# A change to a kernel

A Trainium2 kernel in raw Bass. Each change is traced through the code before it is run; then its result is given, and at the end why.

## The inputs

From the reference program:

~~~python
D_MODEL = 1024
BATCH = 1
SEQ = 1024
DEPTH = 1
PLE_DIM = 256
ATTN_HEADS = 16
HEAD_DIM = 64
ATTN_WIDTH = ATTN_HEADS * HEAD_DIM
POOL_WINDOWS = (2, 4, 8, 16)
N_POOL_GROUPS = len(POOL_WINDOWS)
POOL_GROUP_DIM = 256
POOL_WIDTH = N_POOL_GROUPS * POOL_GROUP_DIM
MIX_WIDTH = ATTN_WIDTH + POOL_WIDTH
Q_BLOCK = 128
EPS = 1e-6
SPLIT_SIZES = (ATTN_WIDTH, ATTN_WIDTH, ATTN_WIDTH, ATTN_WIDTH, ATTN_HEADS, POOL_WIDTH, POOL_WIDTH)
IN_COLS = sum(SPLIT_SIZES)
SPLIT_POINTS = tuple(int(v) for v in np.cumsum(SPLIT_SIZES)[:-1])
kernel_name = "hymba_fox_pool_hybrid"
_drawn_inputs = setup_inputs
def setup_inputs(seed: int = 0) -> dict:
    key = jax.random.key(seed)
    ks = jax.random.split(key, 12)
    f32 = jnp.float32
    x = jax.random.normal(ks[0], (BATCH, SEQ, D_MODEL), f32)
    p = jax.random.normal(ks[1], (DEPTH, BATCH, SEQ, PLE_DIM), f32)
    norm_pre = 1.0 + 0.05 * jax.random.normal(ks[2], (DEPTH, D_MODEL), f32)
    norm_post = 1.0 + 0.05 * jax.random.normal(ks[3], (DEPTH, D_MODEL), f32)
    w_in = jax.random.normal(ks[4], (DEPTH, D_MODEL, IN_COLS), f32) * D_MODEL ** -0.5
    b_f = 3.0 + 0.5 * jax.random.normal(ks[5], (DEPTH, ATTN_HEADS), f32)
    w_pool = jax.random.normal(ks[6], (DEPTH, N_POOL_GROUPS, POOL_GROUP_DIM, POOL_GROUP_DIM), f32) * POOL_GROUP_DIM ** -0.5
    pool_scale = 1.0 + 0.1 * jax.random.normal(ks[7], (DEPTH, POOL_WIDTH), f32)
    w_out = jax.random.normal(ks[8], (DEPTH, MIX_WIDTH, D_MODEL), f32) * MIX_WIDTH ** -0.5
    w_pg = jax.random.normal(ks[9], (DEPTH, D_MODEL, D_MODEL), f32) * D_MODEL ** -0.5
    w_pe = jax.random.normal(ks[10], (DEPTH, PLE_DIM, D_MODEL), f32) * (0.5 * PLE_DIM ** -0.5)
    return {"x": x, "p": p, "norm_pre": norm_pre, "norm_post": norm_post,
            "w_in": w_in, "b_f": b_f, "w_pool": w_pool, "pool_scale": pool_scale,
            "w_out": w_out, "w_pg": w_pg, "w_pe": w_pe}
def setup_inputs(seed=0):
    import zlib
    import numpy as np
    out = dict(_drawn_inputs(seed))
    spreads = {}
    factors = {}
    for name, (base, spread) in spreads.items():
        noise = np.random.default_rng([zlib.crc32(name.encode()), seed]).standard_normal(out[name].shape)
        drawn = base * np.exp(spread * noise) if base else spread * noise
        out[name] = __import__('jax').numpy.asarray(drawn.astype(out[name].dtype))
    for name, factor in factors.items():
        out[name] = (out[name] * factor).astype(out[name].dtype)
    return out
~~~

## The kernel

This version passes the check below. Parts that the changes do not touch are left out, as marked.

~~~python
from contextlib import ExitStack
import concourse.bass as bass
from concourse import mybir
F32 = mybir.dt.float32
F32R = mybir.dt.float32r
BF16 = mybir.dt.bfloat16
ACT = mybir.ActivationFunctionType
ALU = mybir.AluOpType
P = 128
D = 1024
S = 1024
KB = D // P
TB = S // P
HALF = 512
HEADS = 16
DH = 64
PAIRS = HEADS // 2
WINDOWS = (2, 4, 8, 16)
GROUPS = len(WINDOWS)
PAD = max(WINDOWS)
PLE = 256
PB = PLE // P
EPS = 1e-6
SCALE = DH ** -0.5
MASKED = -1e30
COL_Q, COL_K, COL_V, COL_Z = 0, D, 2 * D, 3 * D
COL_F = 4 * D
COL_U = COL_F + HEADS
COL_ZP = COL_U + D
JOB_PAIR = GROUPS
JOB_OUT_POOL = JOB_PAIR + PAIRS
JOB_OUT_ATTN = JOB_OUT_POOL + KB // 4
JOB_PG = JOB_OUT_ATTN + KB // 4
def first_half(job):
    return 2 + 8 * job
TILES = 2 * TB
STEPS = TILES + 3
QUADS = {}
# ... lines 39 to 41 left out
NQUADS = 2 + len(QUADS)
PLAN = [2, 2, 2, 1, 1, 1, 2, 2, 2, 2, 1, 2, 1, 1, 2, 2, 2, 2, 2]
PLAN_LATE = [1, 2, 2, 2, 1, 1, 2, 2, 2, 2, 1, 2, 1, 1, 2, 2, 2, 2, 2]
for _plan in (PLAN, PLAN_LATE):
    assert len(_plan) == STEPS and sum(_plan) == 4 * 2 * (KB // 2)
def quad_first(n):
    return (n - 2, 1) in QUADS
def pieces(plan, n):
    at = sum(plan[:n])
    return [(i // 8, i // 4 % 2, 2 * (i % 4)) for i in range(at, at + plan[n])]
FIRST_UNITS = ((0, 0), (1, 0), (0, 1), (1, 1))
def mix_blocks(n):
    at = 4 * (n + 1)
    return [divmod(i, KB) for i in range(at, min(at + 4, 2 * KB))]
def quad_blocks(n, q):
    return range(4 * q, min(4 * q + 4, n % TB + 1))
def hymba_kernel(nc, x, p, norm_pre, norm_post, w_in, b_f, w_pool, pool_scale, w_out, w_pg, w_pe, ramp, out):
    with ExitStack() as ctx:
        def sem(name):
            return ctx.enter_context(nc.semaphore(name))
        def psum(name, shape):
            return ctx.enter_context(nc.psum_tensor(name, shape, F32))
# ... lines 64 to 66 left out
        def at(name, shape, dt, offset):
            n = 2 if dt == BF16 else 4
            for d in shape[1:]:
                n *= d
            n = (n + 31) // 32 * 32
            assert offset + n <= end, (name, offset + n, end)
            return nc.alloc_sbuf_tensor_at(name, shape, dt, offset=offset), offset + n
        def sb(name, shape, dt=F32):
            t, place[0] = at(name, shape, dt, place[0])
            return t
# ... lines 77 to 79 left out
        w_raw = sb("w_raw", [P, 2, KB, P])
        w_h = sb("w_h", [P, 2, KB, P], F32R)
        w_l = sb("w_l", [P, 2, KB, P], F32R)
        gate = sb("gate", [P, 2, S])
        vT = sb("vT", [P, S])
        ident = sb("ident", [P, P])
        ident_b = sb("ident_b", [P, P], BF16)
        mask_b = sb("mask_b", [P, P], BF16)
        ones = sb("ones", [P, P])
        gpost = sb("gpost", [P, KB])
        pscale = sb("pscale", [P, KB])
        ramp_sb = sb("ramp_sb", [P, GROUPS, PAD])
        bf_sb = sb("bf_sb", [HEADS, 1])
        ssq = sb("ssq", [P, TB])
        rms = sb("rms", [P, TB])
        rinv = sb("rinv", [P, TB])
        eps_sb = sb("eps_sb", [P, 1])
        wait_sb = sb("wait_sb", [P, 1])
        wait_act = sb("wait_act", [P, 1])
        wait_pool = sb("wait_pool", [P, 2])
        neg_max = sb("neg_max", [P, 3])
        den = sb("den", [P, 3])
        rden = sb("rden", [P, 3])
        pv_tmp = sb("pv_tmp", [P, 2, 2 * P])
        pe_raw = sb("pe_raw", [P, 2, PB, P])
        pe_h = sb("pe_h", [P, 2, PB, P], F32R)
        pe_l = sb("pe_l", [P, 2, PB, P], F32R)
        region = place[0]
        q_st, k_st = [], []
        for i in range(2):
            q_st.append(sb(f"q_st{i}", [P, 2, S], F32R))
            k_st.append(sb(f"k_st{i}", [P, 2, S], F32R))
        region2 = place[0]
        k_sw = sb("k_sw", [P, 2, S], F32R)
        pt_h = [sb("pt0_h", [P, 6, 2 * P], F32R), None]
# ... lines 115 to 139 left out
        mix_dram = nc.dram_tensor("mix_scratch", [2 * KB, P, S], F32).ap()
        c8_dram = nc.dram_tensor("c8_scratch", [HEADS, S], F32).ap()
# ... lines 142 to 150 left out
        raw_in = [sem("raw_in0"), sem("raw_in1")]
# ... lines 152 to 171 left out
        w_hi_done = sem("w_hi_done")
        w_lo_done = sem("w_lo_done")
        wp_hi = sem("wp_hi")
        wp_lo = sem("wp_lo")
        pj_ready = sem("pj_ready")
        pj_hi = sem("pj_hi")
        pj_free = sem("pj_free")
# ... lines 179 to 227 left out
        def f32(t):
            return t.bitcast(F32)
        def half(h):
            return slice(h * HALF, (h + 1) * HALF)
        def chunk_col(job, c, pool):
            if pool:
                return job * 256 + ((COL_U if c < 2 else COL_ZP) + P * (c % 2))
            return job * P + (COL_Z, COL_Q, COL_K, COL_V)[c]
        block = ctx.enter_context(nc.Block())
        @block.sync
        def _(sp):
            def load_w(slot, src, split):
                if split is not None:
                    sp.wait_ge(w_lo_done, split)
                sp.dma_start(w_raw[:, slot], src.rearrange("(k p) c -> p k c", p=P)).then_inc(raw_in[slot], 16)
            def load_in(job, c, pool):
                m = (job if pool else job + GROUPS) * 4 + (1 + c)
                split = m - 1 if pool else None if c == 1 else m if c == 0 else m - 1
                load_w((1 + c) % 2, w_in[0, :, bass.ds(chunk_col(job, c, pool), P)], split)
            def load_out(j):
                rows = slice(D, 2 * D) if j < KB else slice(0, D)
                load_w((1 + j) % 2, w_out[0, rows, (j % KB) * P:(j % KB + 1) * P], 4 * JOB_OUT_POOL + j)
            def load_pg(db, par):
                load_w((1 + par) % 2, w_pg[0, :, bass.ds(db * P, P)], db + 4 * JOB_PG)
# ... lines 252 to 263 left out
            def load_wp(g):
                sp.dma_start(wp_raw, w_pool[0, bass.ds(g, 1)].rearrange("g (c p) n -> p (g c) n", p=P)).then_inc(wp_in, 16)
            def store_pool(g):
                for dc in range(2):
                    sp.wait_ge(lin_gated, g * 4 + (2 * dc + 2))
                    sp.dma_start(mix_dram[bass.ds(g * 2 + (KB + dc), 1)].rearrange("a p s -> (a p) s"),
                                 gate[:, dc]).then_inc(gate_stored[dc], 16)
# ... lines 271 to 277 left out
            load_in(1, 1, True)
            def pool_loads(g, last):
                sp.wait_ge(wp_lo, g)
                load_wp(g)
                store_pool(g - 1)
                load_in(g, 2, True)
                load_in(g, 3, True)
                for c in range(2):
                    load_in(0 if last else g + 1, c, not last)
# ... lines 287 to 291 left out
            load_in(0, 3, False)
            def load_cb(pair, hd):
                sp.dma_start(cb[:, hd], c8_dram[bass.ds(pair * 2 + hd, 1), :].broadcast_to([P, S]))\
                  .then_inc(cb_in[hd], 16)
            sp.wait_ge(c8_stored, 16)
            sp.wait_ge(xs_done, TB)
# ... lines 298 to 301 left out
            load_in(1, 1, False)
            def pair_loads(pair, par, last):
                load_in(pair + 1, 2, False)
                load_in(pair + 1, 3, False)
# ... lines 306 to 314 left out
                if last:
                    sp.wait_ge(gate_stored[0], 16 * GROUPS)
                    sp.wait_ge(gate_stored[1], 16 * GROUPS)
                    for h in range(2):
                        sp.wait_ge(pj_ready, first_half(JOB_OUT_POOL) - 1 + h)
                        for y in range(KB):
                            sp.dma_start(hn_l_raw[:, y, half(h)], mix_dram[KB + y, :, half(h)]).then_inc(mix_in[h][y], 16)
# ... lines 322 to 337 left out
            def load_p(i):
                sp.dma_start(p_raw[:], p[0, 0, i * HALF:(i + 1) * HALF].rearrange("(b t) c -> t b c", t=P)).then_inc(p_in, 16)
            def load_pe(db, par):
                sp.dma_start(pe_raw[:, par], w_pe[0, :, bass.ds(db * P, P)].rearrange("(k p) c -> p k c", p=P))\
                  .then_inc(pe_in[par], 16)
# ... lines 343 to 346 left out
            for i in range(TB):
                sp.wait_ge(pj_ready, first_half(JOB_OUT_ATTN) + 2 * i)
                sp.dma_start(x_raw[:, i % 2], x[0, i * P:(i + 1) * P]).then_inc(xr_in[i % 2], 16)
                if i == 0:
# ... lines 351 to 358 left out
            def store_out(u, db, h, b):
                sp.wait_ge(ost_done, u + 1)
                sp.dma_start(out[0, half(h), bass.ds(db * P, P)].rearrange("(b t) c -> t b c", t=P),
                             gate[:, 1, half(b)].rearrange("p (b c) -> p b c", c=P)).then_inc(out_stored[b], 16)
            def gate_loads(db, par):
                load_pg(db + 2, par)
                sp.wait_ge(pe_lo, db + 1)
                load_pe(db + 2, par)
# ... lines 367 to 380 left out
        def _(pe):
            def three(bank, a_h, a_l, b_h, b_l, start, stop, done=None):
                pe.matmul(bank, a_h, b_h, start=start, stop=False)
                pe.matmul(bank, a_h, b_l, start=False, stop=False)
                last = pe.matmul(bank, a_l, b_h, start=False, stop=stop)
                if done is not None:
                    last.then_inc(done, 1)
            def project_f(h, k0, k1):
                for k in range(k0, k1):
                    three(pj[0:HEADS, h], w_h[:, 0, k, 0:HEADS], w_l[:, 0, k, 0:HEADS], hn_h[:, k, half(h)],
                          hn_l[:, k, half(h)], k == 0, k == KB - 1, pj_ready if k == KB - 1 else None)
            def project(slot, h, k0, k1, moving):
                m_h, m_l = moving
                for k in range(k0, k1):
                    three(pj[:, h], w_h[:, slot, k], w_l[:, slot, k], m_h[:, k, half(h)], m_l[:, k, half(h)],
                          k == 0, k == KB - 1, pj_ready if k == KB - 1 else None)
            def piece(job, c, h, k0, k1, moving=(hn_h, hn_l)):
                if k0 == 0:
                    if h == 0:
                        pe.wait_ge(w_lo_done, job * 4 + (c + 2))
                    pe.wait_ge(pj_free, job * 8 + (2 * c + h + 1))
                project((1 + c) % 2, h, k0, k1, moving)
            def transpose_quad(dst, blocks):
                for n, b in enumerate(blocks):
                    last = pe.transpose(dst[:, n, :], b, ident[:])
                return last
            pe.wait_ge(consts, 7)
            def turn_x(i):
                pe.wait_ge(xs_done, i + 1)
                for q in range(2):
                    r = 2 * i + q
                    if r >= 4:
                        pe.wait_ge(xt_lo, r - 3)
                    transpose_quad(ps_bank[:, r % 4].rearrange("p (b t) -> p b t", t=P),
                                   [x_all[:, i, (4 * q + b) * P:(4 * q + b + 1) * P] for b in range(4)])\
                        .then_inc(xt_ready, 1)
# ... lines 417 to 427 left out
            def linear(g):
                pe.wait_ge(pooled, g * 2 + 2)
                pe.wait_ge(wp_lo, g + 1)
                for dc in range(2):
                    for h in range(2):
                        for c in range(2):
                            three(ps_bank[:, 2 * dc + h], wp_h[:, c, dc * P:(dc + 1) * P], wp_l[:, c, dc * P:(dc + 1) * P],
                                  pooled_h[:, c, half(h)], pooled_l[:, c, half(h)], c == 0, c == 1, lin_ready if c else None)
            def job(j):
                for c in range(4):
                    for h in range(2):
                        piece(j, c, h, 0, KB)
# ... lines 440 to 462 left out
            def turn(pair, n, q):
                at_ = pair * NQUADS + QUADS[(n, q)]
                pe.wait_ge(p_ready, pair * TILES + (n + 1))
                pe.wait_ge(t_lo, at_)
                transpose_quad(pt, [e_sb[:, n % 3, b * P:(b + 1) * P] for b in quad_blocks(n, q)]).then_inc(t_ready, 1)
            def turn_v(pair, q):
                if q == 0:
                    pe.wait_ge(pj_free, pair * 8 + (2 + 8 * GROUPS + 8))
                else:
                    pe.wait_ge(t_lo, pair * NQUADS + q)
                transpose_quad(pt, [vT[:, b * P:(b + 1) * P] for b in range(4 * q, 4 * q + 4)]).then_inc(t_ready, 1)
            def values(pair, G):
                hd, g = divmod(G, TB // 2)
                last_quad = QUADS[(2 * G + 1, 1 if 2 * g + 1 >= 4 else 0)]
                pe.wait_ge(t_lo, pair * NQUADS + (last_quad + 1))
                if G >= 1:
                    pe.wait_ge(pv_added, pair * 8 + G)
                top = 2 * g + 1
                for b in range(top + 1):
                    c0 = P if b == top else 0
                    pe.matmul(pv[:, G % 2, c0:], v_s[:, b, hd], pt_h[G % 2][:, b, c0:], start=(b == 0), stop=False)
                    last = pe.matmul(pv[:, G % 2, c0:], v_s[:, b, hd], pt_l[G % 2][:, b, c0:], start=False, stop=(b == top))
                last.then_inc(pv_ready, 1)
            def attend(pair, par, plan, last=False):
                for n in range(STEPS):
                    fill = pieces(plan, n)
                    def filler():
                        if fill:
                            c, h, k0 = fill.pop(0)
                            if last and c == 0:
                                pe.wait_ge(mix_lo_even, h * (KB // 2) + k0 // 2 + 1)
                                pe.wait_ge(mix_lo_odd, h * (KB // 2) + k0 // 2 + 1)
                            piece(pair + (JOB_PAIR + 1), c, h, k0, k0 + 2)
                    if quad_first(n):
                        turn(pair, n - 2, 0)
                    if n < TILES:
                        if n == 0:
                            pe.wait_ge(pj_free, pair * 8 + (first_half(JOB_PAIR) + 6))
                        scores(pair, par, n)
                    if 3 <= n < TILES + 2 and not quad_first(n):
                        turn(pair, n - 2, 0)
                    filler()
                    if n == 0:
                        filler()
                    if n < 2:
                        turn_v(pair, n)
                    elif n == 2:
                        turn(pair, 0, 0)
                    elif quad_first(n):
                        turn(pair, n - 2, 1)
                    elif n == STEPS - 1:
                        values(pair, (n - 4) // 2)
                    while fill:
                        filler()
                    if n >= 4 and n % 2 == 0 and n < STEPS - 1:
                        values(pair, (n - 4) // 2)
# ... lines 519 to 526 left out
            def turn_again(a, c):
                pe.wait_ge(xr_in[c % 2], a * 32 + (c // 2 + 1) * 16)
                for q in range(2):
                    transpose_quad(ps_bank[:, 2 * (c % 2) + q].rearrange("p (b t) -> p b t", t=P),
                                   [x_raw[:, c % 2, (4 * q + b) * P:(4 * q + b + 1) * P] for b in range(4)])\
                        .then_inc(xr_t, 1)
                if c in (1, 2):
                    if c == 1:
                        pe.wait_ge(p_in, a * 16 + 16)
                    transpose_quad((pt[:], pv_bank)[c - 1], [p_raw[:, b, (c - 1) * P:c * P] for b in range(4)])\
                        .then_inc(p_t, 1)
            def sum_squares(h):
                pe.wait_ge(sq_summed, 2 * KB - 1 + h)
                for i in range(4 * h, 4 * h + 4):
                    last = pe.matmul(pj[:, h, i:i + 1], gate[:, 1, i * P:(i + 1) * P], ones[:, 0:1], start=True, stop=True)
                last.then_inc(ssum_ready, 1)
            def spread(h):
                pe.wait_ge(diag_done, h + 1)
                pe.matmul((pt[:], pv_bank)[h].rearrange("p b t -> p (b t)"), ones[:], gate[:, 0, half(h)], start=True, stop=True)\
                  .then_inc(rr_spread, 1)
# ... lines 547 to 563 left out
            piece(JOB_PG - 1, 3, 1, KB - 1, KB, attn)
            def embed(db, par, h, done=None):
                bank = ps_bank[:, 2 * par + h]
                if h == 0:
                    pe.wait_ge(pe_lo, db + 1)
                for k in range(PB):
                    three(bank, pe_h[:, par, k], pe_l[:, par, k], pT_h[:, k, half(h)], pT_l[:, k, half(h)],
                          k == 0, k == PB - 1, done if k == PB - 1 else None)
# ... lines 572 to 575 left out
            sum_squares(1)
            def gate_half(slot, h, b, first=False, done=None, k0=0, k1=KB):
                for k in range(k0, k1):
                    if first:
                        pe.wait_ge(h_lo, h * KB + k + 1)
                    three(pj[:, b], w_h[:, slot, k], w_l[:, slot, k], at_h[:, k, half(h)], at_l[:, k, half(h)],
                          k == 0, k == KB - 1, done if k == KB - 1 else None)
            def turn_out(u, b, first=False):
                pe.wait_ge(oT_done, u + 1)
                if not first:
                    pe.wait_ge(ost_done, u - 1)
                transpose_quad((pt[:], pv_bank)[b], [gate[:, 0, b * HALF + i * P:b * HALF + (i + 1) * P] for i in range(4)])\
                    .then_inc(oT_t, 1)
            for u, (db, h) in enumerate(FIRST_UNITS):
                if u < 2:
                    pe.wait_ge(w_lo_done, 4 * JOB_PG + 2 + db)
                else:
                    pe.wait_ge(sig_done, u - 1)
# ... lines 594 to 601 left out
            with pe.Fori(1, KB // 2) as a:
                for par in range(2):
                    for h in range(2):
                        u = a * 4 + (2 * par + h)
                        if h == 0:
                            pe.wait_ge(w_lo_done, a * 2 + (4 * JOB_PG + 2 + par))
                        pe.wait_ge(sig_done, u - 1)
                        gate_half((1 + par) % 2, h, h)
# ... lines 610 to 615 left out
        def _(act):
            def split_hi(slot, loads):
                act.wait_ge(raw_in[slot], loads * 16)
                act.activation(w_h[:, slot], w_raw[:, slot], ACT.Copy).then_inc(w_hi_done, 1)
            def split_next(job, c):
                act.wait_ge(pj_ready, job * 8 + (2 * c + 2))
                split_hi(c % 2, job * 2 + (c // 2 + 2))
            def x_quads(i):
                for q in range(2):
                    r = 2 * i + q
                    act.wait_ge(xt_ready, r + 1)
                    act.activation(hn_h[:, 4 * q:4 * q + 4, i * P:(i + 1) * P],
                                   ps_bank[:, r % 4].rearrange("p (b t) -> p b t", t=P), ACT.Copy).then_inc(xt_hi, 1)
            act.wait_ge(eps_set, 1)
            act.activation(wait_act[:], eps_sb[:], ACT.Sqrt)
            for i in range(TB):
# ... lines 632 to 637 left out
                if i == 4:
                    act.wait_ge(raw_in[0], 16)
                    act.activation(w_h[:, 0, :, 0:HEADS], w_raw[:, 0, :, 0:HEADS], ACT.Copy).then_inc(w_hi_done, 1)
            x_quads(TB - 2)
            x_quads(TB - 1)
            split_hi(1, 1)
            act.wait_ge(pj_free, 2)
            act.activation(gate[0:HEADS, 1], gate[0:HEADS, 0], ACT.Abs).then_inc(f_act, 1)
            act.wait_ge(f_act, 1)
            act.activation(gate[0:HEADS, 1], gate[0:HEADS, 1], ACT.Exp, scale=-1.0).then_inc(f_act, 1)
            act.wait_ge(f_act, 2)
            act.activation(gate[0:HEADS, 1], gate[0:HEADS, 1], ACT.Ln, bias=1.0).then_inc(f_act, 1)
            def z_half(job, c, h, dst):
                act.wait_ge(pj_ready, job * 8 + (3 + 2 * c + h))
                act.activation(dst, pj[:, h], ACT.Tanh, scale=0.5).then_inc(z_tanh, 1)
            def pool_job(g, first=False):
# ... lines 654 to 668 left out
            with act.Fori(1, GROUPS) as g:
                pool_job(g)
            def evacuate(pair, par, stored, c, h):
                if c == 0 and h == 0:
                    act.wait_ge(gate_stored[par], stored * 16)
                if c == 0:
                    z_half(pair + JOB_PAIR, c, h, gate[:, par, half(h)])
                elif c < 3:
                    act.wait_ge(pj_ready, pair * 8 + (first_half(JOB_PAIR) + 1 + 2 * c + h))
                    for hd in range(2):
                        rows = slice(DH * hd, DH * hd + DH)
                        act.activation((q_st, k_st)[c - 1][par][rows, hd, half(h)], pj[rows, h], ACT.Copy).then_inc(pj_hi, 1)
            for c in range(4):
                split_next(GROUPS, c)
                for h in range(2):
                    evacuate(0, 0, GROUPS, c, h)
            def quad_hi(pair, n, q):
                act.wait_ge(t_ready, pair * NQUADS + (QUADS[(n, q)] + 1))
                G = n // 2
                if G >= 2 and n % 2 == 0 and q == 0:
                    act.wait_ge(pv_ready, pair * 8 + (G - 1))
                bs = quad_blocks(n, q)
                act.activation(pt_h[G % 2][:, bs[0]:bs[-1] + 1, (n % 2) * P:(n % 2 + 1) * P], pt[:, 0:len(bs)], ACT.Copy)\
                   .then_inc(t_hi, 1)
            def v_hi(pair, q):
                act.wait_ge(t_ready, pair * NQUADS + (q + 1))
                act.activation(v_s[:, 4 * q:4 * q + 4, :, 0:DH], pt[:].rearrange("p b (h d) -> p b h d", h=2), ACT.Copy)\
                   .then_inc(t_hi, 1)
            def exps(pair, n):
                act.wait_ge(s_shifted, pair * TILES + (n + 1))
                e = e_sb[:, n % 3, 0:(n % TB + 1) * P]
                act.activation(e, e, ACT.Exp, bias=neg_max[:, n % 3:n % 3 + 1], scale=-1.0,
                               accum_out=den[:, n % 3:n % 3 + 1]).then_inc(e_done, 1)
            def v_copy(pair, G):
                hd = G // 4
                act.wait_ge(pv_ready, pair * 8 + (G + 1))
                if G >= 2:
                    act.wait_ge(attn_gated, pair * 8 + (G - 1))
                act.activation(pv_tmp[DH * hd:DH * hd + DH, G % 2], pv[DH * (1 - hd):DH * (1 - hd) + DH, G % 2], ACT.Copy)\
                   .then_inc(pv_copied, 1)
            def mix_high_pool(y, h):
                act.wait_ge(mix_in[h][y], 16)
                act.activation(hn_h[:, y, half(h)], hn_l_raw[:, y, half(h)], ACT.Copy).then_inc(mix_hi, 1)
            def mix_high_attn(y):
                if y == KB - 1:
                    act.wait_ge(attn_gated, 8 * PAIRS)
                    act.activation(at_h[:, y], gate[:, 1], ACT.Copy).then_inc(mix_hi, 1)
                else:
                    act.wait_ge(mix_in[0][y], 32)
                    act.activation(at_h[:, y], at_l_raw[:, y], ACT.Copy).then_inc(mix_hi, 1)
            def out_copy_pool(c, h, job):
                act.wait_ge(pj_ready, first_half(job) + 2 * c + h + 1)
                act.activation(mixed[:, 4 * (job - JOB_OUT_POOL) + c, half(h)], pj[:, h], ACT.Copy).then_inc(pj_free, 1)
            def attend(pair, nxt, par, stored, plan, last=False):
                def finished(n):
                    for c, h, k0 in pieces(plan, n) if n >= 0 else []:
                        if k0 == KB - 2:
                            if last:
                                out_copy_pool(c, h, JOB_OUT_POOL)
                            else:
                                evacuate(nxt, 1 - par, stored, c, h)
                for n in range(STEPS):
                    fill = pieces(plan, n)
                    if 3 <= n < TILES + 2:
                        quad_hi(pair, n - 2, 0)
                    if n >= 5 and n % 2:
                        v_copy(pair, (n - 5) // 2)
                    finished(n - 1)
                    if quad_first(n):
                        quad_hi(pair, n - 2, 1)
                    if n < TILES:
                        exps(pair, n)
                    if n < 2:
                        v_hi(pair, n)
                    elif n == 2:
                        quad_hi(pair, 0, 0)
                    for h, y in mix_blocks(n) if last else []:
                        mix_high_pool(y, h)
                    for c, h, k0 in fill:
                        if (h, k0) == (0, 0):
                            split_next(pair + (JOB_PAIR + 1), c)
                v_copy(pair, (STEPS - 5) // 2)
                finished(STEPS - 1)
            with act.Fori(0, 3) as a:
                attend(a * 2, a * 2 + 1, 0, a + GROUPS, PLAN)
                attend(a * 2 + 1, a * 2 + 2, 1, a + (GROUPS + 1), PLAN)
            attend(PAIRS - 2, PAIRS - 1, 0, 3 + GROUPS, PLAN)
            for h, y in mix_blocks(-1):
                mix_high_pool(y, h)
            attend(PAIRS - 1, None, 1, None, PLAN_LATE, True)
            for c in range(4):
                split_next(JOB_OUT_POOL + 1, c)
                for y in range(3 * c, min(3 * c + 3, KB)):
                    mix_high_attn(y)
                for h in range(2):
                    out_copy_pool(c, h, JOB_OUT_POOL + 1)
            def turned_again(a, c):
                for q in range(2):
                    act.wait_ge(xr_t, a * 8 + (2 * c + q + 1))
                    act.activation(xT[:, 4 * q:4 * q + 4, bass.ds(a * HALF + c * P, P)],
                                   ps_bank[:, 2 * (c % 2) + q].rearrange("p (b t) -> p b t", t=P), ACT.Copy)\
                       .then_inc(xr_done, 1)
                if c in (1, 2):
                    act.wait_ge(p_t, a * 2 + c)
                    act.activation(pT_h[:, c - 1, bass.ds(a * HALF, HALF)].rearrange("p (b t) -> p b t", t=P),
                                   (pt[:], pv_bank)[c - 1], ACT.Copy).then_inc(p_hi, 1)
            def split_pg(par, loads):
                split_hi((1 + par) % 2, loads)
            def pe_part(par, loads):
                act.wait_ge(pe_in[par], loads * 16)
                act.activation(pe_h[:, par], pe_raw[:, par], ACT.Copy).then_inc(pe_hi, 1)
# ... lines 780 to 785 left out
            def root(h):
                act.wait_ge(ssum_ready, h + 1)
                act.activation(rms[:, 4 * h:4 * h + 4], pj[:, h, 4 * h:4 * h + 4], ACT.Sqrt, bias=eps_sb[:], scale=1.0 / D)\
                   .then_inc(rr_done, 1)
            act.activation(wait_act[:], eps_sb[:], ACT.Sqrt)
            root(0)
            def h_high(n):
                h, k = divmod(n, KB)
                act.wait_ge(h_added, n + 1)
                act.activation(at_h[:, k, half(h)], mixed[:, k, half(h)], ACT.Copy).then_inc(h_hi, 1)
            def sigmoid(u, b, first=False):
                act.wait_ge(gp_ready, u + 1)
                if not first:
                    act.wait_ge(oT_t, u - 1)
                act.activation(gate[:, 0, half(b)], pj[:, b], ACT.Sigmoid).then_inc(sig_done, 1)
            def out_copy(u, b, first=False):
                act.wait_ge(oT_t, u + 1)
                if not first:
                    act.wait_ge(out_stored[b], u * 8 - 8 * b)
                act.activation(gate[:, 1, half(b)].rearrange("p (b c) -> p b c", c=P), (pt[:], pv_bank)[b], ACT.Copy)\
                   .then_inc(ost_done, 1)
            for n in range(2 * KB):
                if n == 1:
                    act.wait_ge(pj_ready, first_half(JOB_PG))
                    split_pg(1, 2 * JOB_PG + 2)
                if n == 5:
# ... lines 812 to 825 left out
            def gate_block(a, par, more):
                for h in range(2):
                    u = a * 4 + (2 * par + h)
                    sigmoid(u, h)
                    if h and more:
                        split_pg(par, a + (2 * JOB_PG + 2 + par))
                        pe_part(par, a + 2)
                    out_copy(u - 2, h)
# ... lines 834 to 841 left out
        def _(pool):
            pool.memset(ident[:], 0.0).then_inc(consts, 1)
            pool.memset(ident_b[:], 0.0).then_inc(consts, 1)
            pool.memset(mask_b[:], 0.0).then_inc(consts, 1)
            pool.memset(ones[:], 1.0).then_inc(consts, 1)
            pool.wait_ge(consts, 4)
            for t in (ident, ident_b):
# ... lines 849 to 852 left out
            def lo(slot, m):
                pool.wait_ge(w_hi_done, m + 1)
                pool.tensor_tensor(w_l[:, slot], w_raw[:, slot], f32(w_h[:, slot]), ALU.subtract).then_inc(w_lo_done, 1)
            pool.wait_ge(g_in, 16)
            for i in range(1, TB, 2):
                pool.wait_ge(x_in[i], 16)
                pool.tensor_tensor(xg[:, i // 2], x_all[:, i], g_pre, ALU.mult).then_inc(xg_done, 1)
                if i == 5:
                    pool.wait_ge(w_hi_done, 1)
                    f_cols = (slice(None), 0, slice(None), slice(0, HEADS))
                    pool.tensor_tensor(w_l[f_cols], w_raw[f_cols], f32(w_h[f_cols]), ALU.subtract).then_inc(w_lo_done, 1)
            lo(1, 1)
            def job_lo(j, c):
                lo(c % 2, j * 4 + (c + 2))
            def pool_job(g):
                job_lo(g, 0)
                pool.wait_ge(wp_hi, g + 1)
                pool.tensor_tensor(wp_l, wp_raw, f32(wp_h), ALU.subtract).then_inc(wp_lo, 1)
                for c in range(1, 4):
                    job_lo(g, c)
            with pool.Fori(0, GROUPS) as g:
                pool_job(g)
            def swap_k(par, hd):
                pool.dma_start(k_sw[DH:P, hd], k_st[par][0:DH, hd]).then_inc(ksw_in[hd], 16)
                pool.dma_start(k_sw[0:DH, hd], k_st[par][DH:P, hd]).then_inc(ksw_in[hd], 16)
            def pair_weights(pair, par):
                for c in range(4):
                    job_lo(pair + (JOB_PAIR + 1), c)
                pool.wait_ge(pj_free, pair * 8 + (first_half(JOB_PAIR + 1) + 6))
                pool.wait_ge(s_ready, pair * TILES + TB)
                pool.tensor_tensor(wait_pool[:, 0:1], ones[:, 0:1], ones[:, 0:1], ALU.subtract)
                swap_k(1 - par, 0)
                pool.wait_ge(s_ready, pair * TILES + TILES)
                pool.tensor_tensor(wait_pool[:, 1:2], ones[:, 0:1], ones[:, 0:1], ALU.subtract)
                swap_k(1 - par, 1)
            for c in range(4):
                job_lo(JOB_PAIR, c)
            pool.wait_ge(pj_free, first_half(JOB_PAIR) + 6)
            swap_k(0, 0)
            swap_k(0, 1)
            with pool.Fori(0, 3) as a:
                pair_weights(a * 2, 0)
                pair_weights(a * 2 + 1, 1)
            pair_weights(PAIRS - 2, 0)
            def mix_low_attn(y):
                pool.wait_ge(mix_hi, 2 * KB + y + 1)
                pool.tensor_tensor(at_l[:, y], at_l_raw[:, y], f32(at_h[:, y]), ALU.subtract).then_inc(mix_lo_even, 1)
            for h in range(2):
                for y in range(0, KB, 2):
                    pool.wait_ge(mix_hi, KB * h + y + 1)
                    pool.tensor_tensor(hn_l[:, y, half(h)], hn_l_raw[:, y, half(h)], f32(hn_h[:, y, half(h)]), ALU.subtract)\
                        .then_inc(mix_lo_even, 1)
            for c in range(4):
                job_lo(JOB_OUT_POOL, c)
            for c in range(4):
                job_lo(JOB_OUT_POOL + 1, c)
                for y in range(3 * c, min(3 * c + 3, KB)):
                    if y % 2 == 0:
                        mix_low_attn(y)
            def pe_low(par, db):
                pool.wait_ge(pe_hi, db + 1)
                pool.tensor_tensor(pe_l[:, par], pe_raw[:, par], f32(pe_h[:, par]), ALU.subtract).then_inc(pe_lo, 1)
            pe_low(0, 0)
            pe_low(1, 1)
            with pool.Fori(JOB_OUT_ATTN, JOB_PG) as j:
                for c in range(4):
                    job_lo(j, c)
            for n in range(2 * KB):
                h, k = divmod(n, KB)
# ... lines 922 to 930 left out
        def _(dve):
            def x_quads(i):
                for q in range(2):
                    r = 2 * i + q
                    dve.wait_ge(xt_hi, r + 1)
                    cols = slice(i * P, (i + 1) * P)
                    dve.tensor_tensor(hn_l[:, 4 * q:4 * q + 4, cols], ps_bank[:, r % 4].rearrange("p (b t) -> p b t", t=P),
                                      f32(hn_h[:, 4 * q:4 * q + 4, cols]), ALU.subtract).then_inc(xt_lo, 1)
            dve.memset(eps_sb[:], EPS).then_inc(eps_set, 1)
            for i in range(TB):
# ... lines 941 to 957 left out
            for h in range(2):
                dve.wait_ge(pj_ready, h + 1)
                if h == 0:
                    dve.wait_ge(ssq_done, TB)
                dve.tensor_scalar(gate[0:HEADS, 0, half(h)], pj[0:HEADS, h], bf_sb[:], -1.0, ALU.add, ALU.mult)\
                   .then_inc(pj_free, 1)
            dve.memset(e_sb[:, 1, 0:PAD], 0.0).then_inc(f_steps, 1)
            dve.wait_ge(f_act, 3)
# ... lines 966 to 973 left out
            def z_half(dst, h, index):
                dve.wait_ge(z_tanh, index + 1)
                dve.scalar_tensor_tensor(out=dst, in0=dst, scalar=1.0, in1=pj[:, h], op0=ALU.add, op1=ALU.mult)\
                   .then_inc(pj_free, 1)
            def gate_linear(g):
                dve.wait_ge(pj_free, 8 * g + 10)
                if g == 0:
                    dve.wait_ge(pscale_half, 1)
                for dc in range(2):
                    for h in range(2):
                        n = 4 * g + 2 * dc + h
                        dve.wait_ge(lin_ready, n + 1)
                        dve.scalar_tensor_tensor(out=gate[:, dc, half(h)], in0=ps_bank[:, 2 * dc + h],
                                                 scalar=pscale[:, 2 * g + dc:2 * g + dc + 1], in1=gate[:, dc, half(h)],
                                                 op0=ALU.mult, op1=ALU.mult).then_inc(lin_gated, 1)
            steps = [0]
            def then(ins):
                ins.then_inc(pool_steps, 1)
                steps[0] += 1
            def pool_window(g, c):
                w = WINDOWS[g]
                u, sums, win = e_sb[:, 0, 0:S], e_sb[:, 1], e_sb[:, 2, 0:S]
                dve.wait_ge(pj_free, 8 * g + 4 + 2 * c)
                if (g, c) == (0, 0):
                    dve.wait_ge(f_steps, 1)
                then(dve.tensor_tensor_scan(sums[:, PAD:], ones[:, 0:1].broadcast_to([P, S]), u, 0.0, ALU.mult, ALU.add))
                dve.wait_ge(pool_steps, steps[0])
                then(dve.tensor_tensor(win, sums[:, PAD:], sums[:, PAD - w:PAD - w + S], ALU.subtract))
                dve.wait_ge(pool_steps, steps[0])
                then(dve.tensor_tensor(win[:, 0:PAD], win[:, 0:PAD], ramp_sb[:, g], ALU.mult))
                dve.wait_ge(pool_steps, steps[0])
                then(dve.scalar_tensor_tensor(out=win, in0=win, scalar=1.0 / w, in1=u, op0=ALU.mult, op1=ALU.subtract))
                dve.wait_ge(pool_steps, steps[0])
                if g > 0:
                    dve.wait_ge(lin_ready, 4 * g)
                then(dve.tensor_copy(pooled_h[:, c], win))
                dve.wait_ge(pool_steps, steps[0])
                dve.tensor_tensor(pooled_l[:, c], win, f32(pooled_h[:, c]), ALU.subtract).then_inc(pooled, 1)
            for g in range(GROUPS):
                if g:
                    gate_linear(g - 1)
                for c in range(4):
                    for h in range(2):
                        if c < 2:
                            dve.wait_ge(pj_ready, 8 * g + 3 + 2 * c + h)
                            dve.tensor_copy(e_sb[:, 0, half(h)], pj[:, h]).then_inc(pj_free, 1)
                        else:
                            z_half(gate[:, c - 2, half(h)], h, 4 * g + 2 * (c - 2) + h)
                    if c < 2:
                        pool_window(g, c)
            gate_linear(GROUPS - 1)
            def evacuate(pair, par, c, h):
                if c == 0:
                    z_half(gate[:, par, half(h)], h, pair * 2 + (4 * GROUPS + h))
                elif c < 3:
                    st = (q_st, k_st)[c - 1][par]
                    for hd in range(2):
                        rows, other = slice(DH * hd, DH * hd + DH), slice(DH * (1 - hd), DH * (1 - hd) + DH)
                        dve.wait_ge(pj_hi, pair * 8 + (4 * c + 2 * h + hd - 3))
                        low = dve.tensor_tensor(st[other, hd, half(h)], pj[rows, h], f32(st[rows, hd, half(h)]), ALU.subtract)
                    low.then_inc(pj_free, 1)
                else:
                    dve.wait_ge(pj_ready, pair * 8 + (8 * GROUPS + 9 + h))
                    dve.tensor_copy(vT[:, half(h)], pj[:, h]).then_inc(pj_free, 1)
            dve.wait_ge(c8_stored, 16)
            for c in range(4):
                for h in range(2):
                    evacuate(0, 0, c, h)
            def wait_scores(pair, n):
                if n % TB == 0:
                    dve.wait_ge(cb_in[n // TB], pair * 16 + 16)
                dve.wait_ge(s_ready, pair * TILES + (n + 1))
                dve.memset(wait_sb[:], 0.0)
            def shift(pair, n):
                hd, w = n // TB, (n % TB + 1) * P
                dve.tensor_tensor_reduce(e_sb[:, n % 3, 0:w], ps[:, n % 2, 0:w], cb[:, hd, 0:w], -SCALE, 3e38,
                                         ALU.add, ALU.min, neg_max[:, n % 3:n % 3 + 1]).then_inc(s_shifted, 1)
            def normalise(pair, n):
                s = slice(n % 3, n % 3 + 1)
                e = e_sb[:, n % 3, 0:(n % TB + 1) * P]
                dve.wait_ge(e_done, pair * TILES + (n + 1))
                dve.reciprocal(rden[:, s], den[:, s]).then_inc(rden_done, 1)
                dve.wait_ge(rden_done, pair * TILES + (n + 1))
                dve.tensor_scalar(e, e, rden[:, s], 0.5, ALU.mult, ALU.mult).then_inc(p_ready, 1)
            def quad_lo(pair, n, q):
                G, bs = n // 2, quad_blocks(n, q)
                at_ = (slice(None), slice(bs[0], bs[-1] + 1), slice((n % 2) * P, (n % 2 + 1) * P))
                dve.wait_ge(t_hi, pair * NQUADS + (QUADS[(n, q)] + 1))
                dve.tensor_tensor(pt_l[G % 2][at_], pt[:, 0:len(bs)], f32(pt_h[G % 2][at_]), ALU.subtract)\
                   .then_inc(t_lo, 1)
            def v_lo(pair, q):
                dve.wait_ge(t_hi, pair * NQUADS + (q + 1))
                dve.tensor_tensor(v_s[:, 4 * q:4 * q + 4, :, DH:P], pt[:].rearrange("p b (h d) -> p b h d", h=2),
                                  f32(v_s[:, 4 * q:4 * q + 4, :, 0:DH]), ALU.subtract).then_inc(t_lo, 1)
            def add_and_gate(pair, par, G):
                hd = G // 4
                rows = slice(DH * hd, DH * hd + DH)
                cols = slice((G % 4) * 2 * P, (G % 4 + 1) * 2 * P)
                dve.wait_ge(pv_copied, pair * 8 + (G + 1))
                dve.tensor_tensor(pv_tmp[rows, G % 2], pv[rows, G % 2], pv_tmp[rows, G % 2], ALU.add).then_inc(pv_added, 1)
                dve.wait_ge(pv_added, pair * 8 + (G + 1))
                dve.tensor_tensor(gate[rows, par, cols], gate[rows, par, cols], pv_tmp[rows, G % 2], ALU.mult)\
                   .then_inc(attn_gated, 1)
            def mix_low_pool(y, h):
                dve.wait_ge(mix_hi, KB * h + y + 1)
                dve.tensor_tensor(hn_l[:, y, half(h)], hn_l_raw[:, y, half(h)], f32(hn_h[:, y, half(h)]), ALU.subtract)\
                   .then_inc(mix_lo_odd, 1)
            def mix_low_attn(y):
                dve.wait_ge(mix_hi, 2 * KB + y + 1)
                src = gate[:, 1] if y == KB - 1 else at_l_raw[:, y]
                dve.tensor_tensor(at_l[:, y], src, f32(at_h[:, y]), ALU.subtract).then_inc(mix_lo_odd, 1)
            def attend(pair, nxt, par, plan, last=False):
                def finished(n):
                    done = [(c, h) for c, h, k0 in pieces(plan, n) if k0 == KB - 2] if n >= 0 and not last else []
                    for c, h in done:
                        evacuate(nxt, 1 - par, c, h)
                    return done
                for n in range(STEPS):
                    if quad_first(n):
                        quad_lo(pair, n - 2, 0)
                    if n < TILES:
                        wait_scores(pair, n)
                        shift(pair, n)
                    if 3 <= n < TILES + 2 and not quad_first(n):
                        quad_lo(pair, n - 2, 0)
                    turn = n >= 5 and n % 2
                    if not finished(n - 1) and turn:
                        add_and_gate(pair, par, (n - 5) // 2)
                        turn = False
                    if quad_first(n):
                        quad_lo(pair, n - 2, 1)
                    if n < TILES:
                        normalise(pair, n)
                    if n < 2:
                        v_lo(pair, n)
                    elif n == 2:
                        quad_lo(pair, 0, 0)
                    if turn:
                        add_and_gate(pair, par, (n - 5) // 2)
                    for h, y in mix_blocks(n) if last else []:
                        if y % 2:
                            mix_low_pool(y, h)
                add_and_gate(pair, par, (STEPS - 5) // 2)
                finished(STEPS - 1)
            with dve.Fori(0, 3) as a:
                attend(a * 2, a * 2 + 1, 0, PLAN)
                attend(a * 2 + 1, a * 2 + 2, 1, PLAN)
            attend(PAIRS - 2, PAIRS - 1, 0, PLAN)
            for h, y in mix_blocks(-1):
                if y % 2:
                    mix_low_pool(y, h)
            attend(PAIRS - 1, None, 1, PLAN_LATE, True)
            for y in range(1, KB, 2):
                mix_low_attn(y)
            dve.wait_ge(mix_lo_odd, KB + KB // 2)
            dve.memset(gate[:, 1], 0.0).then_inc(sum_zeroed, 1)
            dve.wait_ge(sum_zeroed, 1)
            dve.wait_ge(pj_free, first_half(JOB_OUT_ATTN))
            def p_low(c, a):
                dve.wait_ge(p_hi, a * 2 + c)
                cols = bass.ds(a * HALF, HALF)
                dve.tensor_tensor(pT_l[:, c - 1, cols].rearrange("p (b t) -> p b t", t=P), (pt[:], pv_bank)[c - 1],
                                  f32(pT_h[:, c - 1, cols]).rearrange("p (b t) -> p b t", t=P), ALU.subtract)\
                   .then_inc(p_lo, 1)
            def out_half(a, c, h):
                n = a * 8 + (2 * c + h)
                m = mixed[:, bass.ds(a * 4 + c, 1), half(h)].rearrange("p a s -> p (a s)")
                dve.wait_ge(pj_ready, n + (first_half(JOB_OUT_ATTN) + 1))
                dve.tensor_tensor(m, pj[:, h], m, ALU.add).then_inc(pj_free, 1)
                dve.wait_ge(pj_free, n + (first_half(JOB_OUT_ATTN) + 1))
                dve.tensor_tensor(vT[:, half(h)], m, m, ALU.mult).then_inc(squared, 1)
                dve.wait_ge(squared, n + 1)
                dve.tensor_tensor(gate[:, 1, half(h)], gate[:, 1, half(h)], vT[:, half(h)], ALU.add)\
                   .then_inc(sq_summed, 1)
            def out_chunk(a, c):
                for h in range(2):
                    out_half(a, c, h)
                if c in (1, 2):
                    p_low(c, a)
# ... lines 1153 to 1158 left out
            def inverse(h):
                dve.wait_ge(rr_done, h + 1)
                dve.reciprocal(rinv[:, 4 * h:4 * h + 4], rms[:, 4 * h:4 * h + 4]).then_inc(rr_inv, 1)
                dve.wait_ge(rr_inv, h + 1)
                for i in range(4 * h, 4 * h + 4):
                    last = dve.tensor_scalar(gate[:, 0, i * P:(i + 1) * P], ident[:], rinv[:, i:i + 1], None, ALU.mult)
                last.then_inc(diag_done, 1)
            def scale(n):
                h, k = divmod(n, KB)
                if k == 0:
                    dve.wait_ge(rr_spread, h + 1)
                dve.scalar_tensor_tensor(out=mixed[:, k, half(h)], in0=mixed[:, k, half(h)], scalar=gpost[:, k:k + 1],
                                         in1=(pt[:], pv_bank)[h].rearrange("p b t -> p (b t)"),
                                         op0=ALU.mult, op1=ALU.mult).then_inc(h_scaled, 1)
            def h_low(n):
                h, k = divmod(n, KB)
                dve.wait_ge(h_hi, n + 1)
                dve.tensor_tensor(at_l[:, k, half(h)], mixed[:, k, half(h)], f32(at_h[:, k, half(h)]), ALU.subtract)\
                   .then_inc(h_lo, 1)
# ... lines 1178 to 1187 left out
            def finish(u, db, par, h, b):
                g = gate[:, 0, half(b)]
                dve.wait_ge(sig_done, u + 1)
                dve.tensor_tensor(g, ps_bank[:, 2 * par + h], g, ALU.mult).then_inc(gp_mul, 1)
                dve.wait_ge(gp_mul, u + 1)
                dve.tensor_tensor(g, g, mixed[:, bass.ds(db, 1), half(h)].rearrange("p a s -> p (a s)"), ALU.add)\
                   .then_inc(oT_done, 1)
# ... lines 1195 to 1200 left out
_INS = ["x", "p", "norm_pre", "norm_post", "w_in", "b_f", "w_pool", "pool_scale", "w_out", "w_pg", "w_pe"]
def kernel(**inputs):
# ... lines 1203 to 1208 left out
    for name in _INS:
        a = np.ascontiguousarray(inputs[name])
        arrays[f"in_{name}"] = a
        args.append(nc.dram_tensor(f"in_{name}", a.shape, mb.dt.from_np(a.dtype), kind="ExternalInput").ap())
# ... lines 1213 to 1216 left out
    args.append(nc.dram_tensor("in_ramp", ramp.shape, mb.dt.float32, kind="ExternalInput").ap())
    args.append(nc.dram_tensor("out_0", (1, 1024, 1024), mb.dt.float32, kind="ExternalOutput").ap())
# ... lines 1219 to 1222 left out
~~~

## The check

Each version is built for the chip and then run in the instruction-level simulator with its race detector on. The run must end, and the outputs must be finite and agree with the reference within bounds. A version can fail by a data race, a semaphore race, a deadlock, NaN or inf, wrong values, a read of memory that it has not written, or a refusal by the build. The simulator fills memory that was never written with NaN and refuses most reads of bytes that still belong to an earlier tile.

## Change 1, to the kernel above

~~~diff
--- before.py
+++ after.py
@@ -744,9 +744,6 @@
                         quad_hi(pair, 0, 0)
                     for h, y in mix_blocks(n) if last else []:
                         mix_high_pool(y, h)
-                    for c, h, k0 in fill:
-                        if (h, k0) == (0, 0):
-                            split_next(pair + (JOB_PAIR + 1), c)
                 v_copy(pair, (STEPS - 5) // 2)
                 finished(STEPS - 1)
             with act.Fori(0, 3) as a:
@@ -875,9 +872,14 @@
             def swap_k(par, hd):
                 pool.dma_start(k_sw[DH:P, hd], k_st[par][0:DH, hd]).then_inc(ksw_in[hd], 16)
                 pool.dma_start(k_sw[0:DH, hd], k_st[par][DH:P, hd]).then_inc(ksw_in[hd], 16)
+            def job_split(job, c):
+                pool.wait_ge(pj_ready, job * 8 + (2 * c + 2))
+                pool.wait_ge(raw_in[c % 2], job * 32 + (16 * (c // 2) + 32))
+                pool.tensor_copy(w_h[:, c % 2], w_raw[:, c % 2]).then_inc(w_hi_done, 1)
+                job_lo(job, c)
             def pair_weights(pair, par):
                 for c in range(4):
-                    job_lo(pair + (JOB_PAIR + 1), c)
+                    job_split(pair + (JOB_PAIR + 1), c)
                 pool.wait_ge(pj_free, pair * 8 + (first_half(JOB_PAIR + 1) + 6))
                 pool.wait_ge(s_ready, pair * TILES + TB)
                 pool.tensor_tensor(wait_pool[:, 0:1], ones[:, 0:1], ones[:, 0:1], ALU.subtract)
@@ -903,7 +905,7 @@
                     pool.tensor_tensor(hn_l[:, y, half(h)], hn_l_raw[:, y, half(h)], f32(hn_h[:, y, half(h)]), ALU.subtract)\
                         .then_inc(mix_lo_even, 1)
             for c in range(4):
-                job_lo(JOB_OUT_POOL, c)
+                job_split(JOB_OUT_POOL, c)
             for c in range(4):
                 job_lo(JOB_OUT_POOL + 1, c)
                 for y in range(3 * c, min(3 * c + 3, KB)):
@@ -1022,16 +1024,17 @@
                     if c < 2:
                         pool_window(g, c)
             gate_linear(GROUPS - 1)
-            def evacuate(pair, par, c, h):
+            def evacuate(pair, par, c, h, heads=(0, 1)):
                 if c == 0:
                     z_half(gate[:, par, half(h)], h, pair * 2 + (4 * GROUPS + h))
                 elif c < 3:
                     st = (q_st, k_st)[c - 1][par]
-                    for hd in range(2):
+                    for hd in heads:
                         rows, other = slice(DH * hd, DH * hd + DH), slice(DH * (1 - hd), DH * (1 - hd) + DH)
                         dve.wait_ge(pj_hi, pair * 8 + (4 * c + 2 * h + hd - 3))
                         low = dve.tensor_tensor(st[other, hd, half(h)], pj[rows, h], f32(st[rows, hd, half(h)]), ALU.subtract)
-                    low.then_inc(pj_free, 1)
+                    if 1 in heads:
+                        low.then_inc(pj_free, 1)
                 else:
                     dve.wait_ge(pj_ready, pair * 8 + (8 * GROUPS + 9 + h))
                     dve.tensor_copy(vT[:, half(h)], pj[:, h]).then_inc(pj_free, 1)
@@ -1084,10 +1087,7 @@
                 dve.tensor_tensor(at_l[:, y], src, f32(at_h[:, y]), ALU.subtract).then_inc(mix_lo_odd, 1)
             def attend(pair, nxt, par, plan, last=False):
                 def finished(n):
-                    done = [(c, h) for c, h, k0 in pieces(plan, n) if k0 == KB - 2] if n >= 0 and not last else []
-                    for c, h in done:
-                        evacuate(nxt, 1 - par, c, h)
-                    return done
+                    return [(c, h) for c, h, k0 in pieces(plan, n) if k0 == KB - 2] if n >= 0 and not last else []
                 for n in range(STEPS):
                     if quad_first(n):
                         quad_lo(pair, n - 2, 0)
@@ -1097,6 +1097,8 @@
                     if 3 <= n < TILES + 2 and not quad_first(n):
                         quad_lo(pair, n - 2, 0)
                     turn = n >= 5 and n % 2
+                    for c, h in finished(n - 1):
+                        evacuate(nxt, 1 - par, c, h, (0,) if c in (1, 2) else (0, 1))
                     if not finished(n - 1) and turn:
                         add_and_gate(pair, par, (n - 5) // 2)
                         turn = False
@@ -1108,13 +1110,17 @@
                         v_lo(pair, n)
                     elif n == 2:
                         quad_lo(pair, 0, 0)
+                    for c, h in finished(n - 1):
+                        if c in (1, 2):
+                            evacuate(nxt, 1 - par, c, h, (1,))
                     if turn:
                         add_and_gate(pair, par, (n - 5) // 2)
                     for h, y in mix_blocks(n) if last else []:
                         if y % 2:
                             mix_low_pool(y, h)
                 add_and_gate(pair, par, (STEPS - 5) // 2)
-                finished(STEPS - 1)
+                for c, h in finished(STEPS - 1):
+                    evacuate(nxt, 1 - par, c, h)
             with dve.Fori(0, 3) as a:
                 attend(a * 2, a * 2 + 1, 0, PLAN)
                 attend(a * 2 + 1, a * 2 + 2, 1, PLAN)
~~~

### Trace

1. Hunks in diff order.
 - ACT `attend` loses `split_next(pair + (JOB_PAIR + 1), c)`: waits on pj_ready and raw_in, write of w_h, inc of w_hi_done.
 - Pool gains `job_split`: the same two waits, `tensor_copy` w_raw to w_h, inc w_hi_done, then `job_lo`.
 - `pair_weights` calls it for jobs 5 to 11.
 - The tail calls it for job 12 (`JOB_OUT_POOL`); job 13 keeps `job_lo`.
 - DVE `evacuate` gains `heads`; pj_free is incremented only with head 1.
 - DVE `finished` now only lists. Head 0 of c = 1, 2 runs where both heads did, and head 1 after `normalise` and the v_lo/quad_lo branch.
 - `finished(STEPS - 1)` evacuates whole at the end.

2. Operands. The new `pool.tensor_copy(w_h[:, c % 2], w_raw[:, c % 2])` is SBUF to SBUF, F32 to F32R. No PSUM is involved, so the Trainium skill's bar on GpSimd touching PSUM is respected. Pool already writes the F32R w_l, and `dve.tensor_copy(pooled_h[:, c], win)` already casts by copy. No memory is added.

3. Do the copied wait constants agree? ACT had pj_ready >= 8j+2c+2 and raw_in >= 16*(2j + c//2 + 2). Pool has `job * 32 + (16 * (c // 2) + 32)`, the same number. For j = 5, c = 0: pj_ready 42 and raw_in[0] 192. For j = 12, c = 3: pj_ready 104 and raw_in[1] 432. They agree.

4. Is w_h free when Pool overwrites it? Split (j, c) fills slot c%2 for piece c+1, since `project((1 + c) % 2, ...)`. The slot's last reader is piece c-1, and pj_ready 8j+2c+2 counts its second half as finished. That piece itself waited on the w_lo_done of the earlier split, so Pool's earlier reads of the slot are over too. WAR is covered.

5. Same-engine RAW: Pool's copy writes w_h and Pool's `lo` reads it. `lo` has `pool.wait_ge(w_hi_done, m + 1)`. The Trainium skill's GPSIMD page says consecutive Pool instructions are not a barrier and a wait on the producer's semaphore is needed. The wait exists, so everything hangs on whether the value m+1 can come only from that copy.

6. Count w_hi_done. Two increments precede job 0, so split (j, c) should be number 4j+c+3, which is m+1 with m = 4j+c+2.
 - Handover in: ACT does jobs up to 4 through `split_next(GROUPS, c)`, ending at 22. Pool runs `job_lo(JOB_PAIR, 3)`, waiting for 22, before its first copy (5, 0), which makes 23. Between 22 and Pool's takeover ACT adds nothing. That handover is ordered.
 - Middle, j = 8: only Pool increments, and each copy is followed by its own wait. Ordered.

7. Handover out. Job 12 is Pool's: copies make 51, 52, 53, 54. Job 13 is ACT's: `split_next(JOB_OUT_POOL + 1, 0)` should make 55. Must ACT's increment come after Pool's (12, 3) copy and its `lo` wait on 54?
 - ACT first waits pj_ready >= 13*8+2 = 106, all eight halves of job 12. The last, piece (12, 3), waits `w_lo_done` 4*12+5 = 53, which is `job_lo(12, 2)`, not (12, 3).
 - ACT then waits raw_in[0] >= 16*28 = 448, filled by `load_out(5)`, whose split wait is 4*12+5 = 53 as well.
 - Pool's (12, 3) waits only pj_ready 104 and raw_in[1] 432, and yields w_lo_done 54. The first listed consumers of 54 are piece (13, 0), needing 13*4+2 = 54, and `load_out(6)`; neither is needed for pj_ready 106 or raw_in[0] 448.

8. Could something else on ACT order it? In the last `attend` ACT waits on pj_ready, t_ready, s_shifted, pv_ready, attn_gated and mix_in. `mix_high_attn` comes after the split. PE piece (12, 3) waits pj_free 104, incremented by ACT's `out_copy_pool`. DVE's last-attend waits are on ACT and PE results and mix_hi. None observes Pool's (12, 3). Lines 322 to 337 of the sync engine are left out, so an extra wait ahead of `load_out(5)` cannot be excluded, but the printed split value for that load is 53.

9. So after 53, two engines each have an increment with no order between them: Pool's copy (12, 3) and ACT's (13, 0). Pool's `wait_ge(w_hi_done, 54)` can be met by either. If ACT's is first, `lo` reads w_h[:, 1] while the copy may still be running, and the wrong w_l serves piece (13, 0). In the old code ACT made both increments, in queue order. By time the Pool copy usually wins, because it can start two halves of projection earlier, but that is timing, not a semaphore. DVE's explicit `dve.wait_ge(pj_free, first_half(JOB_OUT_ATTN))` before it takes over pj_free from ACT is the kind of line missing here.

10. DVE heads. Does the later head 1 starve PE? Piece (c, h) needs the evacuation of (c-1, h), five entries later in the piece list. At most two entries run per step, so a half finished in step m is next needed in step m+2 at the earliest, while DVE frees it in step m+1. DVE's step m+1 needs PE only through step m+1: `normalise`, `v_lo` or `quad_lo`. No cycle arises. For n = 2, `quad_lo(pair, 0, 0)` needs `turn(pair, 0, 0)` of PE step 2, issued after that step's first filler, and the freed banks are older ones.

11. Does pj_free still cover head 0's read? Head 0 and head 1 are on one strict FIFO queue, and the increment stays on head 1. Different rows are written: `st[other, hd]`. Each head waits its own pj_hi value, e.g. c = 1, h = 0: pair*8+1 then +2. c = 0 and c = 3 run once only, since the second loop tests `c in (1, 2)`. The pj_free totals are unchanged.

12. Deadlock on Pool: job 12's copies come after the mix_low loop, as its `lo` did. Piece (12, 0) needs w_lo_done 50 from (11, 3), done earlier, and mix_lo_even from that loop. Piece (12, 1) needs 51, whose copy waits only for job 11's pieces (pj_ready 98). The order closes.

13. Weighing: operands, constants, WAR and the DVE split hold up. The fault is the w_hi_done handover at job 12 to 13, present in the ordering on every schedule even where timing would keep the values right. The forecast is a semaphore race on w_hi_done at Pool's wait for 54; a data race on w_h is its consequence and ranks second. What remains for a pass is an unseen sync line that orders `load_out(5)` later.

Verdict before the run: it fails with a semaphore race (chance of passing: 12 in 100).

### Result

The version failed with a semaphore race.

~~~text
SemaphoreRace: Activation (I-5827) increments semaphore 153:w_hi_done from 54 to 55 and is not ordered after Pool (I-6463)'s wait for it >= 54, which can be met by Pool (I-6461) (incremented it to 54) and also by this update: on hardware the wait may pass after either.
~~~

## Trying a fix

Steps 7 and 9 found this. Activation's 54-to-55 increment is split (13, 0); Pool's I-6461 is copy (12, 3), and I-6463 its `lo` wait. A repair must put Activation's first job 13 increment after that wait; `w_lo_done` at 54 proves it.

~~~diff
--- before.py
+++ after.py
@@ -754,4 +754,5 @@
                 mix_high_pool(y, h)
             attend(PAIRS - 1, None, 1, None, PLAN_LATE, True)
+            act.wait_ge(w_lo_done, 4 * JOB_OUT_POOL + 6)
             for c in range(4):
                 split_next(JOB_OUT_POOL + 1, c)
~~~

`job_lo(12, 3)` makes `w_lo_done` 54 after its own wait for `w_hi_done` 54, so Activation's 55 now follows that wait. Pool reaches it on `pj_ready` 104 and `raw_in[1]` 432, neither of which needs job 13 or `mix_high_attn`, so no cycle arises. Later `w_lo_done` increments stay in Pool's order. What remains is a memory overlap in left-out lines that Activation's removed waits had ordered; that weighs little. Chance of passing: 86 in 100.

The patched version passed the check.

The run confirms the single wait, with the moved splits and the DVE head split kept; the patched version was not run on a chip. It cures the fault: Activation's first job 13 increment now follows Pool's wait. The "must" before the run is too strict: an order after the increments which that wait counts, the last of them copy (12, 3), would also remove the race. It gives up the chance that this split starts before Pool's `lo` of (12, 3) is done. The printed code shows no second handover to mend. The memory overlap that the forecast feared did not show.

## Why change 1 failed

An increment that a `>=` wait did not count is safe when it is ordered after that wait, or after the increments that the wait counted; it races only when ordered after neither. This is a settled rule of the check. Before the change one engine's queue put all these `w_hi_done` increments in line, so Pool's waits had the second kind of order. A wait on `w_lo_done` gives the first kind.

On hardware, the message says, the wait may pass after either increment. If ACT's came first, `lo` could start with the copy into `w_h[:, 1]` unfinished, since the GPSIMD page of the Trainium skill says the next Pool instruction is not held back. That page shows stale reads only of partitions that a different core wrote. Here the copy and `lo` both span all 128 partitions, so each core reads what it wrote itself, and wrong values on a chip are not shown.

The trace in hindsight. The forecast of the trace was right. Step 7, and step 9 in the two unordered increments, decided it.

Step 10 is false in "DVE frees it in step m+1": for c = 1 and 2 the second head comes after `normalise`, still in that step's body, but a half finished in step 18 is evacuated after the loop, by `finished(STEPS - 1)`.

Step 5 leaves out the GPSIMD page's condition that a different core wrote the partitions, so the wrong `w_l` of step 9 does not follow from that page.

Step 8 rested partly on left-out sync lines, lines 322 to 337; the message settles that nothing there orders the pair. Its list of DVE waits leaves out `cb_in`, which a load on the sync engine raises. Step 12 is false in "waits only": the copy for (12, 0) also waits for `raw_in[0]` 416, which `load_out(1)` fills after `w_lo_done` 49, so the order still closes.

The failing run left the DVE head split open. The patched version keeps it and passed, so the check finds no fault in it.

To carry over. When part of a semaphore's increments moves to another engine, check at each handover that the new engine's first increment is ordered after each earlier `>=` wait on that semaphore that does not count it, or after the increments which that wait counts. An order after the data that the new engine needs is not enough by itself.
